# A change to a kernel

A Trainium2 kernel in Tile. Each change is traced through the code before it is run; then its result is given, and at the end why.

## The inputs

From the reference program:

~~~python
D_MODEL = 1024
BATCH = 1
SEQ = 256
DEPTH = 2
DEC_BATCH = 8
DEC_SEQ = 8
PAST_LEN = 2048
PAGE_SIZE = 128
GLA_HEADS = 4
GLA_DK = D_MODEL // 8
GLA_DV = D_MODEL // 4
GLA_GATE_RANK = 16
GLA_GATE_NORM = 16.0
GLA_CHUNK = 64
RWKV_HEAD = 64
RWKV_HEADS = D_MODEL // RWKV_HEAD
RWKV_WIDTH = RWKV_HEADS * RWKV_HEAD
RWKV_DECAY_LORA = 64
RWKV_A_LORA = 64
RWKV_G_LORA = 128
RWKV_GN_EPS = 64e-5
LRU_WIDTH = D_MODEL
LRU_BLOCKS = 8
LRU_BLOCK = LRU_WIDTH // LRU_BLOCKS
LRU_C = 8.0
CONV_W = 4
SSD_INNER = D_MODEL
SSD_HEADDIM = 64
SSD_HEADS = SSD_INNER // SSD_HEADDIM
SSD_GROUPS = 2
SSD_STATE = 128
SSD_CHUNK = 64
SSD_CONV_CH = SSD_INNER + 2 * SSD_GROUPS * SSD_STATE
D_FF = -(-8 * D_MODEL // (3 * 256)) * 256
NORM_EPS = 1e-6
GLA_COLS = 2 * GLA_HEADS * GLA_DK + 2 * GLA_HEADS * GLA_DV + GLA_GATE_RANK
RWKV_COLS = 3 * RWKV_WIDTH + RWKV_DECAY_LORA + RWKV_A_LORA + RWKV_G_LORA
IN0 = GLA_COLS + RWKV_COLS
MIX0 = GLA_HEADS * GLA_DV + RWKV_WIDTH
~~~

The reference program's inputs, by name, type and shape:

~~~text
x_prompt: float32 [1, 256, 1024]
x_sample: float32 [8, 8, 1024]
state_gla: float32 [8, 4, 128, 256]
state_rwkv: float32 [8, 16, 64, 64]
state_rwkv_shift: float32 [8, 3328]
state_lru: float32 [8, 1024]
state_lru_conv: float32 [8, 3, 1024]
state_ssd: float32 [8, 16, 64, 128]
state_ssd_conv: float32 [8, 3, 1536]
w_in0: float32 [1024, 6416]
gla_w_a2: float32 [16, 512]
gla_b_a: float32 [512]
gla_g_norm: float32 [256]
rwkv_mu: float32 [3328]
rwkv_w0: float32 [1024]
rwkv_w2: float32 [64, 1024]
rwkv_a0: float32 [1024]
rwkv_a2: float32 [64, 1024]
rwkv_g2: float32 [128, 1024]
rwkv_k_k: float32 [1024]
rwkv_k_a: float32 [1024]
rwkv_r_k: float32 [16, 64]
rwkv_ln_w: float32 [1024]
rwkv_ln_b: float32 [1024]
w_out0: float32 [2048, 1024]
w_in1: float32 [1024, 4624]
lru_conv_w: float32 [4, 1024]
lru_conv_b: float32 [1024]
lru_w_r: float32 [8, 128, 128]
lru_b_r: float32 [8, 128]
lru_w_i: float32 [8, 128, 128]
lru_b_i: float32 [8, 128]
lru_lambda: float32 [1024]
ssd_conv_w: float32 [4, 1536]
ssd_conv_b: float32 [1536]
ssd_dt_bias: float32 [16]
ssd_a_log: float32 [16]
ssd_d: float32 [16]
ssd_norm_w: float32 [1024]
w_out1: float32 [2048, 1024]
g_mix: float32 [2, 1024]
g_ffn: float32 [2, 1024]
w_ffn_gate: float32 [2, 1024, 2816]
w_ffn_up: float32 [2, 1024, 2816]
w_ffn_down: float32 [2, 2816, 1024]
g_final: float32 [1024]
~~~

## The kernel

This version passes the check below. Parts that the changes do not touch are left out, as marked.

~~~python
import math
from contextlib import ExitStack
import concourse.bass as bass
import concourse.tile as tile
from concourse import mybir
from concourse._compat import with_exitstack
from concourse.masks import make_identity
F32 = mybir.dt.float32
F32R = mybir.dt.float32r
I32 = mybir.dt.int32
AF = mybir.ActivationFunctionType
OP = mybir.AluOpType
AX = mybir.AxisListType
PSUM = bass.MemoryType.PSUM
P = 128
D = 1024
KD = 8
NP_ = 256
NS = 64
NT = 320
NB = 8
DFF = 2816
KF = DFF // P
R0 = 3088
GAMMA = math.exp(-0.5)
LNEXP = "natural_log_exp_and_others"
class Net:
    def __init__(self, ctx, tc, A, O):
        self.ctx, self.tc, self.nc, self.A, self.O = ctx, tc, tc.nc, A, O
        self.n = 0
        self.cst = ctx.enter_context(tc.tile_pool(name="cst", bufs=1))
        self.wp = ctx.enter_context(tc.tile_pool(name="wp", bufs=1))
        self.xp = ctx.enter_context(tc.tile_pool(name="xp", bufs=1))
        self.sp = ctx.enter_context(tc.tile_pool(name="sp", bufs=1))
        self.ps = ctx.enter_context(tc.tile_pool(name="ps", bufs=1, space=PSUM))
        self.dr = ctx.enter_context(tc.tile_pool(name="dr", bufs=1, space=bass.MemoryType.DRAM))
        self.NSP = 8
        self.wide, self.turn, self.nlo = False, 0, 0
        self.dq = self.nc.sync
        self.NACC, self.NMX, self.NBX = self.PS
    def nm(self, s):
        self.n += 1
        return f"{s}_{self.n}"
    def t(self, pool, shape, tag, bufs=1, dt=F32):
        bufs = self.BUFS.get(tag, bufs)
        return pool.tile(list(shape), dt, name=self.nm(tag), tag=tag, bufs=bufs)
    def acc(self):
        self.turn += 1
        return self.bx() if self.wide and self.turn % 5 in (1, 3) else self.t(self.ps, [P, 512], "acc", self.NACC)
    def mx(self):
        return self.t(self.ps, [P, 512], "mx", self.NMX)
    def bx(self):
        return self.t(self.ps, [P, 512], "bx", self.NBX) if self.NBX else self.mx()
    def traced(self):
        return self.nc.cur_bb.bb.instructions
    def after(self, start, ins):
        for i in self.traced()[start:]:
            if i.engine is not None:
                self.tc.add_manual_dep(i, ins.name, mybir.DependencyInfo(
                    mybir.DependencyClass.NoSync, mybir.DependencyReason.DATA), reason="order of the stages")
    def tables(self, name):
        t = self.traced()
        ins = next(i for i in reversed(t) if i.engine == mybir.EngineType.Activation)
        start = len(t)
        self.nc.scalar.preload_act_table_set(name)
        self.after(start, ins)
    def act(self, out, in_, f, scale=1.0, bias=None):
        if bias is None:
            self.nc.scalar.activation(out, in_, f, scale=scale)
        else:
            self.nc.scalar.activation(out, in_, f, scale=scale, bias=bias)
    def tt(self, out, a, b, op, eng=None):
        (eng or self.nc.vector).tensor_tensor(out, a, b, op=op)
    def stt(self, out, a, s, b, op0, op1):
        self.nc.vector.scalar_tensor_tensor(out, a, s, b, op0=op0, op1=op1)
    def mm(self, out, l, r, start=True, stop=True):
        self.nc.tensor.matmul(out, l, r, start=start, stop=stop)
    def tr(self, out, in_):
        k = in_.shape[0]
        self.nc.tensor.transpose(out, in_, self.ident[:k, :k])
    def sel(self, ap, pattern, base, cm, fill=0.0, op=None):
        self.nc.gpsimd.affine_select(out=ap, in_=ap, pattern=pattern, compare_op=op or OP.is_ge,
                                     fill=fill, base=base, channel_multiplier=cm)
# ... lines 84 to 100 left out
    def rows_in(self, out, rows):
        ps = self.mx()
        n = rows.shape[0]
        for r0 in range(0, n, P):
            k = min(P, n - r0)
            s = self.t(self.cst, [P, P], "rows", 3)
            self.dq.dma_start(out=s[:k], in_=rows[r0:r0 + k])
            self.tr(ps[:, r0:r0 + k], s[:k])
        self.nc.vector.tensor_copy(out, ps[:, :n])
    def rows_out(self, cols, *dst):
        n = cols.shape[1]
        for r0 in range(0, n, P):
            k = min(P, n - r0)
            ps = self.mx()
            self.tr(ps[:k, :P], cols[:, r0:r0 + k])
            s = self.t(self.cst, [P, P], "rows", 3)
            self.nc.vector.tensor_copy(s[:k], ps[:k, :P])
            for c0, rows in dst:
                lo, hi = max(r0, c0), min(r0 + k, c0 + rows.shape[0])
                if lo < hi:
                    self.dq.dma_start(out=rows[lo - c0:hi - c0], in_=s[lo - r0:hi - r0])
    def params(self, pool, tag, specs, dq=None):
        nc = self.nc
        rows = sum(s[2] for s in specs)
        raw = self.t(self.cst, [P, P], "rows", 3)
        at, r = {}, 0
# ... lines 127 to 130 left out
        ps = self.mx()
# ... lines 132 to 135 left out
    def spread(self, dst, src):
        self.nc.gpsimd.tensor_copy(dst[:, :, 0:8], src.rearrange("p (b t) -> p b t", t=8))
    def split(self, src, pool=False):
        s = self.t(self.sp, [P, 2, NT], "sp", self.NSP, F32R)
        self.act(s[:, 0, :], src, AF.Copy)
        self.tt(s[:, 1, :], src, s[:, 0, :].bitcast(F32), OP.subtract, self.nc.gpsimd if pool else None)
        return s
    def wraw(self, w, r0, nk, c0, nc_):
        raw = self.t(self.wp, [P, 8, P], "wraw", 3)
        self.nc.sync.dma_start(out=raw[:, :nk, :nc_],
                               in_=w[r0:r0 + nk * P, c0:c0 + nc_].rearrange("(k p) c -> p k c", p=P))
        return raw
    def wload(self, w, r0, nk, c0, nc_):
        raw = self.early.pop(0) if self.early else self.wraw(w, r0, nk, c0, nc_)
        res = []
        for k0 in range(0, nk, 4):
            n = min(4, nk - k0)
            hi, lo = (self.t(self.wp, [P, 4, P], t, 5, F32R)[:, :n, :nc_] for t in ("whi", "wlo"))
            r = raw[:, k0:k0 + n, :nc_]
            self.act(hi, r, AF.Copy)
            self.nlo += 1
            self.tt(lo, r, hi.bitcast(F32), OP.subtract, self.nc.gpsimd if not self.wide and self.nlo % self.PLO == 0 else None)
            res += [(hi[:, k], lo[:, k]) for k in range(n)]
        return res
    def lin(self, acc, w, r0, xs, c0, nc_=P, start=True, stop=True):
        n = len(xs)
        for k0 in range(0, n, 8):
            nk = min(8, n - k0)
            for k, (hi, lo) in enumerate(self.wload(w, r0 + k0 * P, nk, c0, nc_)):
                x = xs[k0 + k]
                a = start and k0 + k == 0
                z = stop and k0 + k == n - 1
                o = acc[:nc_, :NT]
                self.mm(o, hi, x[:, 0, :], a, False)
                self.mm(o, hi, x[:, 1, :], False, False)
                self.mm(o, lo, x[:, 0, :], False, z)
    def rstd(self, sq, n, eps, out):
        ps = self.mx()
        for i, s in enumerate(sq):
            self.mm(ps[:, :NT], self.ones, s, i == 0, i == len(sq) - 1)
        self.act(out, ps[:, :NT], AF.Ln, 1.0 / n, self.eps[eps])
        self.act(out, out, AF.Exp, -0.5)
    def sumsq(self, x, c, tmp, eng=None, tables=LNEXP):
        if c == 0:
            self.sq = []
        self.sq.append(tmp())
        self.act(self.sq[-1], x[:, c, :], AF.Square)
        if 0 < c < KD - 1:
            q = self.sq.pop()
            self.tt(self.sq[0], self.sq[0], q, OP.add, eng or self.nc.gpsimd)
        if c == KD - 2 and tables:
            self.tables(tables)
    def norm_r(self, sq=None):
        r = self.t(self.cst, [P, NT], "nr")
        self.rstd(sq or self.sq, D, 1e-6, r)
        return r
    def norm(self, tmp, x, g, r, room, first, when):
# ... lines 193 to 207 left out
        return h
    def proj(self, h, w, c0, n=P):
        a = self.acc()
        if h.first == 0:
            self.lin(a, w, 0, h.x, c0, n)
            return a[:n, :NT]
        h.first -= 1
        h.calls += 1
        self.lin(a, w, 0, h.raw, c0, n)
        t = h.tmp()[:n]
        self.tt(t, a[:n, :NT], h.r[:n], OP.mult)
        if h.calls == h.when:
            h.x = []
            for c in range(KD):
                y = self.t(self.sp, [P, NT], "hy", 2)
                self.stt(y, h.src[:, c, :], h.g[:, c:c + 1], h.r, OP.mult, OP.mult)
                h.x.append(self.split(y, c % 3 == 2 and not self.wide))
        return t
    def new_x(self):
        return self.t(self.xp, [P, KD, NT], "x")
    def load_x(self, pool):
        nc, A = self.nc, self.A
# ... lines 230 to 232 left out
        for hf in range(2):
# ... lines 234 to 240 left out
    def turn_x(self, raws):
        for c in range(KD):
            ps = self.acc()
            for g in range(3):
                r, n = raws[c // 4 * 3 + g]
                self.tr(ps[:, g * P:g * P + n], r[:n, c % 4 * P:(c % 4 + 1) * P])
            self.nc.vector.tensor_copy(self.x[:, c, :], ps[:, :NT])
    def ffn(self, layer, g, r, last=None, aside=None):
        nc, A = self.nc, self.A
        wg, wu, wd = (A[n][layer] for n in ('w_ffn_gate', 'w_ffn_up', 'w_ffn_down'))
        with self.tc.tile_pool(name=f"ffn{layer}", bufs=1, reuse_waits="tile") as p:
# ... lines 252 to 280 left out
    def out_proj(self, w, chunks, tmp, xd=None):
        for i in range(0, len(chunks), 8):
            xs = []
            for _, c in chunks[i:i + 8]:
                if c.tensor.name.startswith("gd"):
                    t = self.t(self.m0, [P, NT], "go", self.NGO)
                    self.nc.sync.dma_start(out=t, in_=c)
                    c = t
                xs.append(self.split(c))
            if xd is not None:
                self.x = self.new_x()
                self.nc.sync.dma_start(out=self.x, in_=xd)
                xd = None
            for m in range(KD):
                a = self.acc()
                self.lin(a, w, chunks[i][0], xs, m * P)
                self.tt(self.x[:, m, :], self.x[:, m, :], a[:, :NT], OP.add)
                if i + 8 >= len(chunks):
                    self.sumsq(self.x, m, tmp)
        return self.norm_r()
    def final(self, p, g):
        nc, O = self.nc, self.O
# ... lines 303 to 306 left out
        def chunk(c):
            y = self.t(p, [P, NT], "fy", 2)
            self.act(y, self.x[:, c, :], AF.Copy, g[:, c:c + 1])
            z = f.z = self.mx()
            for i, (c0, _) in enumerate(cols):
                self.tr(z[:, i * P:(i + 1) * P], y[:, c0:c0 + P])
            if c < KD - 1:
                nc.vector.tensor_copy(o[:, :, c * P:(c + 1) * P], z[:, :384].rearrange("p (i v) -> p i v", i=3))
# ... lines 315 to 335 left out
    def masks0(self, pool):
# ... lines 337 to 377 left out
        nc.gpsimd.memset(self.rst[:, NP_::8], 0.0)
    def mix_shift(self, acc, ch, dst):
        nc = self.nc
        m = self.prev[ch % 2]
        self.act(dst, acc, AF.Copy, self.omu[:, ch:ch + 1])
        self.act(m[:, 1:NT], acc[:, 0:NT - 1], AF.Copy, self.p0['mu'][:, ch:ch + 1])
        nc.vector.tensor_copy(self.shg[:, :, ch], acc[:, 255:NT:8])
        nc.gpsimd.tensor_copy(m[:, NP_::8], self.shT[:, :, ch])
        self.tt(dst, dst, m, OP.add, nc.gpsimd)
    def layer0(self):
        nc, A, O, tc = self.nc, self.A, self.O, self.tc
        with ExitStack() as cx:
            self.l0 = p = cx.enter_context(tc.tile_pool(name="l0", bufs=1, reuse_waits="tile"))
            self.m0 = cx.enter_context(tc.tile_pool(name="m0", bufs=1, reuse_waits="tile"))
# ... lines 392 to 419 left out
            W = A['w_in0']
# ... lines 421 to 431 left out
            G = self.gla_front(h, W)
# ... lines 433 to 448 left out
    def shift_out(self):
        v = lambda o: o.rearrange("b (c p) -> (b c) p", p=P)
        self.rows_out(self.shg.rearrange("p j c -> p (j c)"), (0, v(self.O[4])), (26, v(self.O[11])))
    PS = 3, 3, 2
    NG0, NGO = 7, 4
    PLO = 99999
    BUFS = {'AR': 2, 'BV': 2, 'wc': 2}
    def f1(self, role, bufs=1):
        return self.t(self.m0, [P, NT], role, bufs)
    def vp(self):
        return self.t(self.m0, [P, 384], "vp", 2)
    def b2(self):
        return self.t(self.m0, [P, 512], "b2", 4)
# ... lines 462 to 491 left out
    def rwkv_back(self, q):
        self.rwkv_sample(q)
        self.rwkv_inverse(q)
        self.rwkv_prompt(q)
        return self.rwkv_norm(q)
    def rwkv_pair(self, q, m, i, h, W, kr, kn):
# ... lines 498 to 504 left out
        for dst, ch in ((r, m), (v, 16 + m)):
# ... lines 506 to 508 left out
        self.dq.dma_start(out=wa[0:64], in_=self.A['rwkv_w2'][:, cs])
        self.dq.dma_start(out=wa[64:128], in_=self.A['rwkv_a2'][:, cs])
# ... lines 511 to 530 left out
        BK = self.t(self.m0, [P, 640], "BK", 2).rearrange("p (c a t) -> p c a t", c=5, a=2)
# ... lines 532 to 576 left out
    def solve(self, U, X, tmp, n):
        nc = self.nc
        r = U.shape[0]
        nc.gpsimd.memset(X, 0.0)
        Xf = X.rearrange("p a b -> p (a b)")
        nc.gpsimd.memset(Xf[:, 0::n + 1], 1.0)
        for i in range(n - 2, -1, -1):
            k = n - 1 - i
            t3 = tmp[:, :k * k].rearrange("p (c j) -> p c j", j=k)
            self.tt(t3, X[:, i + 1:, i + 1:].rearrange("p j c -> p c j"),
                    U[:, i, i + 1:].unsqueeze(1).to_broadcast([r, k, k]), OP.mult)
            nc.vector.tensor_reduce(X[:, i, i + 1:], t3, axis=AX.X, op=OP.add, negate=True)
    def rwkv_inverse_s(self, q):
# ... lines 590 to 592 left out
        U, X, T = t[:32, 512:576], t[:32, 576:640], t[:32, 640:704]
# ... lines 594 to 614 left out
    def rwkv_inverse(self, q):
        nc = self.nc
        A = self.t(self.m0, [P, 512], "UA", 1)
        T = self.t(self.m0, [P, 512], "T", 1)
        U = self.t(self.m0, [P, 16, 16], "U", 1)
        X = self.t(self.m0, [P, 16, 8], "X", 1)
# ... lines 621 to 654 left out
        DT = T[0:64].rearrange("p (h g t) -> p h g t", h=2, g=8)
# ... lines 656 to 704 left out
    def rwkv_sa(self, q, c, R):
        pair = [self.bx(), self.bx()]
        for m in range(2):
            for hh in range(2):
                hs = slice(hh * 64, hh * 64 + 64)
                self.mm(pair[hh][0:64, m * 64:m * 64 + 64], (q.Tt[hs, m, c, :] if c < 4 else q.Ts[hs, m, :]),
                        R[hs, m, :])
        for hh in range(2):
            hs, z = slice(hh * 64, hh * 64 + 64), pair[hh]
            self.act(q.SV[0:64, :, c, hs], z[0:64, :128].rearrange("p (m k) -> p m k", m=2), AF.Copy, -1.0)
    def rwkv_y(self, q, c, S):
        z = self.bx()
        for m in range(2):
            for hh in range(2):
                hs = slice(hh * 64, hh * 64 + 64)
                if S is not None:
                    self.mm(z[hs, m * 64:m * 64 + 64], S[hs, m, :], q.AR[hs, m, c, 1, :], m == 0, False)
        for m in range(2):
            for hh in range(2):
                hs = slice(hh * 64, hh * 64 + 64)
                self.mm(z[hs, m * 64:m * 64 + 64], q.SV[:, m, c, hs], q.G[:, m, c, hh, :], S is None and m == 0, m == 1)
        return z[:, :128].rearrange("p (m t) -> p m t", m=2)
    def rwkv_prompt(self, q):
        nc = self.nc
        S = None
        for c in range(4):
            R = q.BV[:, :, c, :]
            if c:
# ... lines 733 to 737 left out
                R = self.t(self.m0, [P, 2, 64], "rw", 2)
# ... lines 739 to 756 left out
            S = Sn
# ... lines 758 to 762 left out
        self.dq.dma_start(out=self.O[3][0, q.n * 4:q.n * 4 + 4].rearrange("h v k -> v h k"),
                            in_=o.rearrange("v (h k) -> v h k", k=64))
    def rwkv_sample(self, q):
        nc, A, O = self.nc, self.A, self.O
# ... lines 767 to 788 left out
        zz = z[:, :256].rearrange("p (m b a t) -> p m b a t", m=2, b=NB, a=2)
        RT = self.t(self.m0, [P, 2, 64], "rw", 2)
# ... lines 791 to 799 left out
        R = self.t(self.m0, [P, 2, 64], "rw", 2)
# ... lines 801 to 829 left out
    def rwkv_norm(self, q):
        nc, p0 = self.nc, self.p0
        yc, sq = (self.t(self.m0, [P, 2, NT], "fn", 2) for _ in range(2))
        for i in range(2):
            Y = q.BV[:, i].rearrange("p c t -> p (c t)")
# ... lines 835 to 878 left out
    def stack(self, src, first):
        t = self.g1_(F32R)
        v = t[:, :256].rearrange("p (b a t) -> p b a t", b=NB, a=4)
        hi, lo = (v[:, :, 0::2], v[:, :, 1::2]) if first else (v[:, :, 0:2], v[:, :, 2:4])
        s = src[:, NP_:NT].rearrange("p (b t) -> p b t", t=8)
        for a in range(2):
            self.act(hi[:, :, a], s, AF.Copy)
        for a in range(2):
            self.tt(lo[:, :, a], s, hi[:, :, 0].bitcast(F32), OP.subtract)
        return t
    def g1_(self, dt=F32):
        return self.t(self.m0, [P, NT], "gg", self.NG0, dt)
    def gla_front(self, h, W):
        nc, A, O, p0 = self.nc, self.A, self.O, self.p0
# ... lines 893 to 896 left out
        self.dq.dma_start(out=a2, in_=A['gla_w_a2'])
        self.act(al, self.proj(h, W, 2048, 16), AF.Copy)
        b = self.t(self.m0, [P, 4, NT], "gb")
        M = [self.g1_() for _ in range(4)]
# ... lines 901 to 914 left out
    def gla_head(self, i, G, h, W):
        nc, A, O = self.nc, self.A, self.O
# ... lines 917 to 929 left out
        QZ = self.QZ[i % 2]
# ... lines 931 to 938 left out
        PT = self.PT[i % 2]
# ... lines 940 to 973 left out
        S = [None]
# ... lines 975 to 987 left out
        self.dq.dma_start(out=O[2][0, i], in_=S[4])
        o = [self.t(self.m0, [P, NT], "go", self.NGO) for _ in range(2)]
        Z = [self.mx(), self.mx()]
# ... lines 991 to 1064 left out
    def masks1(self, pool):
        nc = self.nc
        self.mk1p, self.mk1s = self.t(pool, [P, 64], "mk1p"), self.t(pool, [64, 64], "mk1s")
        nc.gpsimd.memset(self.mk1p, 1.0)
        nc.gpsimd.memset(self.mk1s, 1.0)
        for b in (0, 64):
            self.sel(self.mk1p[b:b + 64], [[1, 64]], 0, -1)
        self.sel(self.mk1s, [[1, 64]], 0, -1)
        self.sel(self.mk1s.rearrange("p (b t) -> p b t", t=8), [[-8, 8], [0, 8]], 0, 1)
        self.last = []
        for r in (63, 127):
            t = self.t(pool, [P, P], f"last{r}")
            nc.gpsimd.memset(t, 1.0)
            self.sel(t, [[0, P]], -r, 1)
            self.sel(t, [[0, P]], r, -1)
            self.last.append(t)
        m = self.t(pool, [P, 4], "mk32")
        nc.gpsimd.memset(m, 1.0)
# ... lines 1083 to 1088 left out
        nc.gpsimd.memset(self.rs16[:, NP_::8], 0.0)
        self.idr1 = self.t(pool, [P, P], "idr1", 1, F32R)
        nc.vector.tensor_copy(self.idr1, self.ident)
    def g1(self, dt=F32):
        return self.t(self.m1, [P, NT], "g1", self.NG1, dt)
    LS, LM, CP, LC = 0, 0, 0, 0
    TB = 'n'
    CE_, NXP = 0, 3
    XC0, XCF, XC1 = 1, 3, 3
    ORD = 's0A4B'
    NG1, NS4, L1F, FF = 10, 13, 4, 4
    def s4(self):
        return self.t(self.m1, [P, 1024], "s4", self.NS4)
    def conv(self, acc, ch, n, w, b, st, out):
        nc = self.nc
        E = self.CE_ and nc.gpsimd or nc.vector
        tap = lambda j: w[:, j * n + ch:j * n + ch + 1]
        v = lambda t, m: t.rearrange("p (b j c) -> p b j c", j=3, c=n)[:, :, :, ch]
        x, y = self.cx[ch % 3], self.t(self.m1, [P, 347], "cy", self.NXP)
        xs, ys = (t[:, 259:].rearrange("p (b t) -> p b t", t=11) for t in (x, y))
        E.tensor_copy(xs[:, :, 0:3], v(st[0], 8))
        self.act(x[:, 3:259], acc[:, 0:NP_], AF.Copy)
        self.act(xs[:, :, 3:], acc[:, NP_:NT].rearrange("p (b t) -> p b t", t=8), AF.Copy)
        after = v(st[1], 9)
        nc.gpsimd.tensor_copy(after[:, 0:8], xs[:, :, 8:])
        nc.gpsimd.tensor_copy(after[:, 8], x[:, 256:259])
        self.act(y[:, :344], x[:, :344], AF.Identity, tap(0), b[:, ch:ch + 1])
        for j in (1, 2):
            self.stt(y[:, :344], x[:, j:j + 344], tap(j), y[:, :344], OP.mult, OP.add)
        self.stt(out[:, :NP_], x[:, 3:259], tap(3), y[:, :NP_], OP.mult, OP.add)
        self.stt(out[:, NP_:].rearrange("p (b t) -> p b t", t=8), xs[:, :, 3:], tap(3), ys[:, :, 0:8], OP.mult, OP.add)
    def conv_states(self, state, n, tag):
        st = self.t(self.l1, [P, 24 * n], tag + "i")
        self.rows_in(st, state.rearrange("b j (c p) -> (b j c) p", p=P))
        return st, self.t(self.l1, [P, 27 * n], tag + "o")
    def conv_out(self, st, n, prompt, sample):
        r = lambda o: o.rearrange("b j (c p) -> (b j c) p", p=P)
        self.rows_out(st[1], (0, r(sample)), (24 * n, r(prompt)))
    def layer1_prep(self, _):
        nc, A, O, tc = self.nc, self.A, self.O, self.tc
        p = self.l1
        rows = lambda n: A[n].rearrange("(n p) -> n p", p=P)
        flat = lambda n: A[n].rearrange("a (n p) -> (a n) p", p=P)
        p1 = self.params(p, "p1", [('lw', flat('lru_conv_w'), 32), ('lb', rows('lru_conv_b'), 8),
                                   ('br', A['lru_b_r'], 8), ('bi', A['lru_b_i'], 8),
                                   ('lam', rows('lru_lambda'), 8)])
        p1.update(self.params(p, "p2", [('sw', flat('ssd_conv_w'), 48), ('sb', rows('ssd_conv_b'), 12),
                                        ('nw', rows('ssd_norm_w'), 8)]))
        self.p1 = p1
# ... lines 1138 to 1141 left out
        nl, pl = self.t(p, [P, 8], "nl"), self.t(p, [P, 8], "pl")
        with tc.tile_pool(name="spl", bufs=1, reuse_waits="tile") as q:
            nc.vector.tensor_scalar(nl, p1['lam'], -1.0, None, op0=OP.mult)
            self.softplus(lambda r, n: self.t(q, [r, n], 'spl', 3), pl, nl)
        nc.vector.tensor_scalar(nl, pl, -4.0, None, op0=OP.mult)
        nc.vector.tensor_scalar(pl, pl, 4.0, None, op0=OP.mult)
        self.nl, self.pl = nl, pl
        v16 = self.t(p, [16, 2], "v16")
        for i, n in enumerate(('ssd_dt_bias', 'ssd_a_log')):
            self.dq.dma_start(out=v16[:, i:i + 1], in_=A[n].rearrange("(h a) -> h a", a=1))
        self.act(v16[:, 1:2], v16[:, 1:2], AF.Exp)
        nc.vector.tensor_scalar(v16[:, 1:2], v16[:, 1:2], -1.0, None, op0=OP.mult)
        self.v16 = v16
        self.dcol = self.t(p, [P, 8], "dcol")
        for hh in range(2):
            self.dq.dma_start(out=self.dcol[hh * 64:hh * 64 + 64],
                                in_=A['ssd_d'].rearrange("(m a) -> a m", a=2)[hh].partition_broadcast(64))
        self.lpad = self.conv_states(A['state_lru_conv'], 8, "lst")
        self.spad = self.conv_states(A['state_ssd_conv'], 12, "sst")
        self.lsT, self.lsg = self.t(p, [P, 8, 8], "lsT"), self.t(p, [P, 9, 8], "lsg")
        self.rows_in(self.lsT.rearrange("p b n -> p (b n)"), A['state_lru'].rearrange("b (n p) -> (b n) p", p=P))
    def layer1(self, r):
        nc, A, O, tc = self.nc, self.A, self.O, self.tc
        with ExitStack() as cx:
            self.m1 = cx.enter_context(tc.tile_pool(name="m1", bufs=1, reuse_waits="tile"))
            room = []
            for _ in range(8):
                room.append(self.t(self.m1, [P, 1024], "s4", self.NS4, F32R)[:, :640].rearrange("p (a t) -> p a t", a=2))
            h = self.norm(self.g1, self.x, self.g['m1'], r, lambda: room.pop(0), self.L1F, self.XC1 + 1)
            self.cx = [self.t(self.m1, [P, 347], f"cx{i}") for i in range(3)]
            for x in self.cx:
                nc.gpsimd.memset(x[:, 0:3], 0.0)
            W = A['w_in1']
            ssd, lru = [], []
            s = self.ssd_dt(h, W)
            for k in self.ORD:
                if k in '04':
                    lru += self.lru_front(int(k), h, W)
                elif k == 's':
                    self.ssd_front(s, h, W)
                else:
                    ssd += self.ssd_back(s, h, W, ("AB".index(k),), lambda n: self.lru_gate(n, lru[n], h, W))
            return self.out_proj(A['w_out1'], [(0, c) for c in lru] + [(1024, c) for c in ssd], self.g1)
    def lru_front(self, n0, h, W):
        nc, A, p1 = self.nc, self.A, self.p1
        E = self.t(self.m1, [P, 4, NT], "lre", 1)
        ai = []
        for k in range(4):
            n = n0 + k
            col = lambda t: t[:, n:n + 1]
            a = self.proj(h, W, 1024 + n * P)
            xc = self.g1()
            self.conv(a, n, 8, p1['lw'], p1['lb'], self.lpad, xc)
            th = []
            for nm_, b in (('lru_w_r', self.hbr), ('lru_w_i', self.hbi)):
                w = self.t(self.m1, [P, P], "lrw", 2)
                self.dq.dma_start(out=w, in_=A[nm_][n])
                z = self.mx()
                self.mm(z[:, :NT], w, xc)
                t = self.g1()
                self.act(t, z[:, :NT], AF.Tanh, 0.5, col(b))
                th.append(t)
            r, i = th
            av, e = self.g1(), E[:, k, :]
            self.act(av, r, AF.Exp, col(self.nl), col(self.nl))
            self.act(r, r, AF.Tanh, col(self.pl), col(self.pl))
            self.act(e, av, AF.Square)
            self.stt(e, e, 1.0, r, OP.add, OP.mult)
            self.stt(i, i, 1.0, xc, OP.add, OP.mult)
            ai.append((av, i))
        self.act(E, E, AF.Sqrt, 0.25)
        res = []
        for k in range(4):
            n = n0 + k
            av, i = ai[k]
            self.tt(i, i, E[:, k, :], OP.mult, nc.gpsimd)
            t8 = self.t(self.m1, [P, 8], "t8", 2)
            self.tt(t8, av[:, NP_::8], self.lsT[:, :, n], OP.mult)
            self.tt(i[:, NP_::8], i[:, NP_::8], t8, OP.add)
            nc.vector.memset(av[:, NP_::8], 0.0)
            hs = self.t(self.l1, [P, NT], "mo", 8)
            nc.vector.tensor_tensor_scan(hs, av, i, 0.0, op0=OP.mult, op1=OP.add)
            nc.vector.tensor_copy(self.lsg[:, :, n], hs[:, 255:NT:8])
            res.append(hs)
        return res
    def lru_gate(self, n, hs, h, W):
        x, s = self.g1(), self.g1()
        self.act(x, self.proj(h, W, n * P), AF.Copy)
        self.act(s, x, AF.Square)
        self.stt(s, s, 1.0 / 0.044715, x, OP.add, OP.mult)
        self.act(s, s, AF.Tanh, 0.044715 * math.sqrt(2.0 / math.pi))
        self.stt(s, s, 1.0, x, OP.add, OP.mult)
        self.stt(hs, s, 0.5, hs, OP.mult, OP.mult)
    def layer1_states(self, _):
        O = self.O
        self.conv_out(self.lpad, 8, O[6], O[13])
        self.conv_out(self.spad, 12, O[8], O[15])
        v = lambda o: o.rearrange("b (n p) -> (b n) p", p=P)
        self.rows_out(self.lsg.rearrange("p j n -> p (j n)"), (0, v(O[5])), (8, v(O[12])))
    def ssd_dt(self, h, W):
        nc, A, O, p1 = self.nc, self.A, self.O, self.p1
        q = type("Ssd", (), {})()
        pl = self.m1
        R = self.t(pl, [96, NT], "R3")
# ... lines 1246 to 1249 left out
        ps = self.mx()
# ... lines 1251 to 1257 left out
        ps = self.mx()
# ... lines 1259 to 1276 left out
        csd, ecd, dwd = (self.t(self.dr, s, n) for s, n in (([5, 16, 64], "csd"), ([16, NT], "ecd"), ([16, NS], "dwd")))
        self.dq.dma_start(out=csd.rearrange("c h t -> h c t"), in_=cs.rearrange("h (c t) -> h c t", t=64))
        self.dq.dma_start(out=ecd, in_=ec)
        self.dq.dma_start(out=dwd, in_=dw)
        q.L = [self.s4().rearrange("p (h t) -> p h t", t=64) for _ in range(2)]
        q.Ls = self.s4()[:64].rearrange("p (h t) -> p h t", t=64)
        for c2 in range(2):
            for g in range(2):
                self.dq.dma_start(out=q.L[g][c2 * 64:c2 * 64 + 64].rearrange("p h t -> p (h t)"),
                                    in_=csd[2 * g + c2].rearrange("h t -> (h t)").partition_broadcast(64))
        self.dq.dma_start(out=q.Ls.rearrange("p h t -> p (h t)"),
                            in_=csd[4].rearrange("h t -> (h t)").partition_broadcast(64))
        q.CE, q.DW = self.t(pl, [P, 8, NT], "CE"), self.t(pl, [P, 8, NS], "DW")
        for m in range(8):
            for hh in range(2):
                r = slice(hh * 64, hh * 64 + 64)
                self.dq.dma_start(out=q.CE[r, m, :], in_=ecd[2 * m + hh].partition_broadcast(64))
                self.dq.dma_start(out=q.DW[r, m, :], in_=dwd[2 * m + hh].partition_broadcast(64))
        ps = self.mx()
        for g, n in ((0, P), (1, P), (2, 64)):
            self.tr(ps[:n, g * 96:g * 96 + 96], R[:, g * P:g * P + n])
        TK = self.t(pl, [P, 3, 96], "TK")
        nc.vector.tensor_copy(TK[:, 0:2], ps[:, :192].rearrange("p (g c) -> p g c", g=2))
        nc.vector.tensor_copy(TK[:64, 2], ps[:64, 192:288])
        ps = self.mx()
        for c in range(4):
            self.mm(ps[:, c * 16:c * 16 + 16], self.last[c % 2], TK[:, c // 2, 32:48])
        dec = self.t(pl, [P, 4, 16], "dec")
        self.act(dec, ps[:, :64].rearrange("p (c h) -> p c h", c=4), AF.Exp)
        for x, tk, r in ((q.L[0], TK[:, 0, 32:48], P), (q.L[1], TK[:, 1, 32:48], P), (q.Ls, TK[:64, 2, 32:48], 64)):
            self.tt(x, x, tk.unsqueeze(2).to_broadcast([r, 16, 64]), OP.subtract, self.LS and nc.gpsimd)
            (nc.gpsimd if self.LM else nc.vector).tensor_scalar(x, x, 0.0, None, op0=OP.min)
            self.act(x, x, AF.Exp)
        q.TK, q.dec = TK, dec
        return q
    def ssd_front(self, q, h, W):
        nc, A, O, p1 = self.nc, self.A, self.O, self.p1
        pl, TK, dec = self.m1, q.TK, q.dec
        def silu(ch, pool, tag, bufs):
            a = self.proj(h, W, 3072 + ch * P)
            y = self.g1()
            self.conv(a, ch, 12, p1['sw'], p1['sb'], self.spad, y)
            o = self.t(pool, [P, NT], tag, bufs)
            self.act(o, y, AF.Silu)
            return o
        B, q.C = [], []
        for gr in range(2):
            B.append(silu(8 + gr, pl, "bc", 4))
            q.C.append(silu(10 + gr, pl, "bc", 4))
        for gr in range(2):
            z = self.mx()
            for c in range(4):
                o = slice((c % 2) * 64, (c % 2) * 64 + 64)
                t = slice(c * 64, c * 64 + 64)
                self.mm(z[o, (c // 2) * 64:(c // 2) * 64 + 64], B[gr][:, t], q.C[gr][:, t])
            self.mm(z[0:64, 128:192], B[gr][:, NP_:], q.C[gr][:, NP_:])
            cb = self.g1()
            hs = slice(gr * 8, gr * 8 + 8)
            for g in range(2):
                self.tt(cb[:, g * 64:g * 64 + 64], z[:, g * 64:g * 64 + 64], self.mk1p, OP.mult)
                self.tt(q.L[g][:, hs], q.L[g][:, hs], cb[:, g * 64:g * 64 + 64].unsqueeze(1).to_broadcast([P, 8, 64]),
                        OP.mult, self.LC and nc.gpsimd)
            self.tt(cb[:64, 128:192], z[:64, 128:192], self.mk1s, OP.mult)
            self.tt(q.Ls[:, hs], q.Ls[:, hs], cb[:64, 128:192].unsqueeze(1).to_broadcast([64, 8, 64]), OP.mult,
                    self.LC and nc.gpsimd)
        BT = self.t(pl, [P, 2, 2, P], "BT")
        z = self.mx()
        for gr in range(2):
            for g in range(2):
                self.tr(z[:, (gr * 2 + g) * P:(gr * 2 + g + 1) * P], B[gr][:, g * P:(g + 1) * P])
        self.act(BT, z.rearrange("p (a g s) -> p a g s", a=2, g=2), AF.Copy)
        q.Bx = []
        for gr in range(2):
            s = self.stack1(B[gr][:, NP_:], False)
            z = self.t(self.ps, [P, 512], "mx", self.NMX, F32R)
            for g in range(2):
                nc.tensor.transpose(z[:, g * P:(g + 1) * P], s[:, g * P:(g + 1) * P], self.idr1)
            x = self.t(pl, [P, 2, 4, P], "Bx", 2, F32R)
            b = self.g1()
            self.act(b[:, :256], z[:, :256].bitcast(F32), AF.Copy)
            for g in range(2):
                self.tt(x[:, g], b[:, g * P:(g + 1) * P].unsqueeze(1).to_broadcast([P, 4, P]),
                        self.mk32.unsqueeze(2).to_broadcast([P, 4, P]), OP.mult, nc.gpsimd)
            q.Bx.append(x)
        q.xs = [silu(m, pl, "xs", 8) for m in range(8)]
        q.XD = [self.s4().rearrange("p (h e) -> p h e", e=64) for _ in range(3)]
        XW = [self.s4().rearrange("p (h e) -> p h e", e=64) for _ in range(2)]
        for g, n in ((0, P), (1, P), (2, 64)):
            for hf in range(2):
                z = self.mx()
                for m in range(4):
                    self.tr(z[:n, m * P:(m + 1) * P], q.xs[hf * 4 + m][:, g * P:g * P + n])
                hs = slice(hf * 8, hf * 8 + 8)
                self.tt(q.XD[g][:n, hs], z[:n].rearrange("p (h e) -> p h e", e=64),
                        TK[:n, g, hs].unsqueeze(2).to_broadcast([n, 8, 64]), OP.mult)
                if g < 2:
                    self.tt(XW[g][:, hs], q.XD[g][:, hs],
                            TK[:, g, 64 + hf * 8:72 + hf * 8].unsqueeze(2).to_broadcast([P, 8, 64]), OP.mult,
                            nc.gpsimd)
        q.S = [None]
        for c2 in range(2):
            new = [self.s4().rearrange("p (h e) -> p h e", e=64) for _ in range(2)]
            for gr in range(2):
                pair = [self.mx(), self.mx()]
                hs = slice(gr * 8, gr * 8 + 8)
                for x in range(2):
                    r = slice(x * 64, x * 64 + 64)
                    self.mm(pair[x], BT[r, gr, c2, :], XW[c2][r, hs].rearrange("p h e -> p (h e)"))
                for x in range(2):
                    c, S, zz = 2 * c2 + x, new[x], pair[x].rearrange("p (h e) -> p h e", e=64)
                    if c:
                        old = new[0] if x else q.S[-1]
                        self.tt(S[:, hs], old[:, hs], dec[:, c, hs].unsqueeze(2).to_broadcast([P, 8, 64]), OP.mult,
                                nc.gpsimd)
                        self.tt(S[:, hs], S[:, hs], zz, OP.add)
                    else:
                        self.act(S[:, hs], zz, AF.Copy)
            q.S += new
        S = q.S.pop()
        o = self.s4().rearrange("p (m s) -> p m s", m=8)
        for hf in range(2):
            z = self.mx()
            for m in range(4):
                mm_ = hf * 4 + m
                self.tr(z[:, m * P:(m + 1) * P], S[:, 2 * mm_:2 * mm_ + 2].rearrange("p h e -> p (h e)"))
            self.act(o[:, hf * 4:hf * 4 + 4], z.rearrange("p (m s) -> p m s", m=4), AF.Copy)
        self.dq.dma_start(out=O[7][0].rearrange("(m a) e s -> (a e) m s", a=2), in_=o)
        return q
    def stack1(self, s, first):
        t = self.g1(F32R)
        v = t[:, :256].rearrange("p (b a t) -> p b a t", b=NB, a=4)
        hi, lo = (v[:, :, 0::2], v[:, :, 1::2]) if first else (v[:, :, 0:2], v[:, :, 2:4])
        s = s.rearrange("p (b t) -> p b t", t=8)
        for a in range(2):
            self.act(hi[:, :, a], s, AF.Copy)
        for a in range(2):
            self.tt(lo[:, :, a], s, hi[:, :, 0].bitcast(F32), OP.subtract)
        return t
    def ssd_back(self, q, h, W, groups, aside=None):
        out = []
        for gr in groups:
            ys, ss = [], None
            q.CZ = self.t(self.m1, [P, 8, 32], "cz", 1)
            self.nc.gpsimd.memset(q.CZ, 0.0)
            self.spread(q.CZ, q.C[gr][:, NP_:])
            for m in range(gr * 4, gr * 4 + 4):
                y = self.ssd_pair(q, m, h, W)
                ys.append(y)
                if aside:
                    aside(m)
                sq = self.g1()
                self.act(sq, y, AF.Square)
                if ss is None:
                    ss = sq
                else:
                    self.tt(ss, ss, sq, OP.add, self.nc.gpsimd)
            r = self.g1()
            if 's' in self.TB:
                self.tables(LNEXP)
            self.rstd([ss], 512, 1e-5, r)
            for m, y in zip(range(gr * 4, gr * 4 + 4), ys):
                self.stt(y, y, self.p1['nw'][:, m:m + 1], r, OP.mult, OP.mult)
            out += ys
        return out
    def ssd_pair(self, q, m, h, W):
        nc, A, O = self.nc, self.A, self.O
        gr = m // 4
        N = self.s4().rearrange("p (b s) -> p b s", b=NB)
        self.dq.dma_start(out=N, in_=A['state_ssd'][:, 2 * m:2 * m + 2].rearrange("b a e s -> (a e) b s"))
        T = self.s4().rearrange("p (b s) -> p b s", b=NB)
        for hf in range(2):
            z = self.mx()
            for b in range(4):
                self.tr(z[:, b * P:(b + 1) * P], N[:, hf * 4 + b, :])
            self.act(T[:, hf * 4:hf * 4 + 4], z.rearrange("p (b s) -> p b s", b=4), AF.Copy)
        I = self.mx()
        for c in range(1, 4):
            self.mm(I[:, c * 64:c * 64 + 64], q.S[c][:, 2 * m:2 * m + 2].rearrange("p h e -> p (h e)"),
                    q.C[gr][:, c * 64:c * 64 + 64], c == 1, False)
        z = self.mx()
        for hf in range(2):
            for b in range(4):
                self.mm(z[32 * b:32 * b + 32, hf * P:(hf + 1) * P], q.CZ[:, hf * 4 + b, :], T[:, hf * 4 + b, :],
                        hf == 0, hf == 1)
        yt = self.g1()
        self.act(yt[:, :256], z[:, :256], AF.Copy)
        for hf in range(2):
            c0 = NP_ + hf * 32
            self.mm(I[:, c0:c0 + 32], yt[:, hf * P:(hf + 1) * P], self.pick.rearrange("p b t -> p (b t)"), False, hf == 1)
        E, F = self.mx(), self.mx()
        for hh in range(2):
            o = slice(hh * 64, hh * 64 + 64)
            hd = 2 * m + hh
            for c in range(4):
                r = slice((c % 2) * 64, (c % 2) * 64 + 64)
                self.mm((E, F)[c % 2][o, c * 64:c * 64 + 64], q.XD[c // 2][r, hd, :], q.L[c // 2][r, hd, :])
            self.mm(E[o, NP_:NT], q.XD[2][:64, hd, :], q.Ls[:, hd, :])
        xw = self.g1()
        self.tt(xw[:, :NS], q.xs[m][:, NP_:], q.DW[:, m, :], OP.mult)
        y = q.xs[m]
        t = self.g1()
        self.tt(t[:, 64:NT], I[:, 64:NT], q.CE[:, m, 64:NT], OP.mult)
        d = self.dcol[:, m:m + 1]
        nc.vector.tensor_scalar(y[:, 0:64], q.xs[m][:, 0:64], d, None, op0=OP.mult)
        self.stt(y[:, 64:NT], q.xs[m][:, 64:NT], d, t[:, 64:NT], OP.mult, OP.add)
        v = lambda x, a, n: x[:, :NT].rearrange("p (c t) -> p c t", t=64)[:, a:a + 2 * n - 1:2, :]
        self.tt(v(y, 0, 3), v(y, 0, 3), v(E, 0, 3), OP.add)
        self.tt(v(y, 1, 2), v(y, 1, 2), v(F, 1, 2), OP.add)
        s = self.stack1(xw[:, :NS], True)
        z = self.t(self.ps, [P, 512], "mx", self.NMX, F32R)
        for g in range(2):
            nc.tensor.transpose(z[:, g * P:(g + 1) * P], s[:, g * P:(g + 1) * P], self.idr1)
        st = self.g1(F32R)
        self.act(st[:, :256], z[:, :256], AF.Copy)
        for g in range(2):
# ... lines 1492 to 1497 left out
        self.dq.dma_start(out=O[14][:, 2 * m:2 * m + 2].rearrange("b a e s -> (a e) b s"), in_=N)
# ... lines 1499 to 1504 left out
def body(ctx, tc, A, O):
    n = Net(ctx, tc, A, O)
    with tc.tile_pool(name="xin", bufs=1) as p:
# ... lines 1508 to 1517 left out
    n.l1 = ctx.enter_context(tc.tile_pool(name="l1", bufs=1, reuse_waits="tile"))
# ... lines 1519 to 1521 left out
_INS = ['x_prompt', 'x_sample', 'state_gla', 'state_rwkv', 'state_rwkv_shift', 'state_lru', 'state_lru_conv',
# ... lines 1523 to 1527 left out
_OUTS = [(1, 256, 1024), (8, 8, 1024),
         (1, 4, 128, 256), (1, 16, 64, 64), (1, 3328), (1, 1024), (1, 3, 1024), (1, 16, 64, 128), (1, 3, 1536),
         (8, 4, 128, 256), (8, 16, 64, 64), (8, 3328), (8, 1024), (8, 3, 1024), (8, 16, 64, 128), (8, 3, 1536)]
def kernel(**inputs):
# ... lines 1532 to 1535 left out
    arrays, A, O = {}, {}, []
    for name in _INS:
        a = _np.ascontiguousarray(inputs[name])
        arrays[f"in_{name}_dram"] = a
        A[name] = nc.dram_tensor(f"in_{name}_dram", a.shape, mybir.dt.from_np(a.dtype), kind="ExternalInput").ap()
    for i, shape in enumerate(_OUTS):
        O.append(nc.dram_tensor(f"out_{i}_dram", shape, F32, kind="ExternalOutput").ap())
# ... lines 1543 to 1547 left out
~~~

## The check

Each version is built for the chip and then run in the instruction-level simulator with its race detector on. The run must end, and the outputs must be finite and agree with the reference within bounds. A version can fail by a data race, a semaphore race, a deadlock, NaN or inf, wrong values, a read of memory that it has not written, or a refusal by the build. The simulator fills memory that was never written with NaN and refuses most reads of bytes that still belong to an earlier tile. Tile gives a tile its slot at its first write; tiles of one tag take their slots in the order in which the code first writes them, while other ready work may be reordered; a deadlock over slots is found when the kernel is built.

## Change 1, to the kernel above

~~~diff
--- before.py
+++ after.py
@@ -1095,7 +1095,7 @@
     TB = 'n'
     CE_, NXP = 0, 3
     XC0, XCF, XC1 = 1, 3, 3
-    ORD = 's0A4B'
+    ORD = 's0At4B'
     NG1, NS4, L1F, FF = 10, 13, 4, 4
     def s4(self):
         return self.t(self.m1, [P, 1024], "s4", self.NS4)
@@ -1179,6 +1179,9 @@
                     lru += self.lru_front(int(k), h, W)
                 elif k == 's':
                     self.ssd_front(s, h, W)
+                    self.ssd_half(s, 0, h, W)
+                elif k == 't':
+                    self.ssd_half(s, 1, h, W)
                 else:
                     ssd += self.ssd_back(s, h, W, ("AB".index(k),), lambda n: self.lru_gate(n, lru[n], h, W))
             return self.out_proj(A['w_out1'], [(0, c) for c in lru] + [(1024, c) for c in ssd], self.g1)
@@ -1309,37 +1312,22 @@
             self.act(x, x, AF.Exp)
         q.TK, q.dec = TK, dec
         return q
+    def ssd_in(self, h, W, ch, pool, tag, bufs):
+        a = self.proj(h, W, 3072 + ch * P)
+        y = self.g1()
+        self.conv(a, ch, 12, self.p1['sw'], self.p1['sb'], self.spad, y)
+        o = self.t(pool, [P, NT], tag, bufs)
+        self.act(o, y, AF.Silu)
+        return o
     def ssd_front(self, q, h, W):
-        nc, A, O, p1 = self.nc, self.A, self.O, self.p1
-        pl, TK, dec = self.m1, q.TK, q.dec
-        def silu(ch, pool, tag, bufs):
-            a = self.proj(h, W, 3072 + ch * P)
-            y = self.g1()
-            self.conv(a, ch, 12, p1['sw'], p1['sb'], self.spad, y)
-            o = self.t(pool, [P, NT], tag, bufs)
-            self.act(o, y, AF.Silu)
-            return o
-        B, q.C = [], []
+        nc, pl = self.nc, self.m1
+        silu = lambda *a: self.ssd_in(h, W, *a)
+        q.B, q.C = [], []
+        B = q.B
         for gr in range(2):
             B.append(silu(8 + gr, pl, "bc", 4))
             q.C.append(silu(10 + gr, pl, "bc", 4))
-        for gr in range(2):
-            z = self.mx()
-            for c in range(4):
-                o = slice((c % 2) * 64, (c % 2) * 64 + 64)
-                t = slice(c * 64, c * 64 + 64)
-                self.mm(z[o, (c // 2) * 64:(c // 2) * 64 + 64], B[gr][:, t], q.C[gr][:, t])
-            self.mm(z[0:64, 128:192], B[gr][:, NP_:], q.C[gr][:, NP_:])
-            cb = self.g1()
-            hs = slice(gr * 8, gr * 8 + 8)
-            for g in range(2):
-                self.tt(cb[:, g * 64:g * 64 + 64], z[:, g * 64:g * 64 + 64], self.mk1p, OP.mult)
-                self.tt(q.L[g][:, hs], q.L[g][:, hs], cb[:, g * 64:g * 64 + 64].unsqueeze(1).to_broadcast([P, 8, 64]),
-                        OP.mult, self.LC and nc.gpsimd)
-            self.tt(cb[:64, 128:192], z[:64, 128:192], self.mk1s, OP.mult)
-            self.tt(q.Ls[:, hs], q.Ls[:, hs], cb[:64, 128:192].unsqueeze(1).to_broadcast([64, 8, 64]), OP.mult,
-                    self.LC and nc.gpsimd)
-        BT = self.t(pl, [P, 2, 2, P], "BT")
+        BT = q.BT = self.t(pl, [P, 2, 2, P], "BT")
         z = self.mx()
         for gr in range(2):
             for g in range(2):
@@ -1358,50 +1346,58 @@
                 self.tt(x[:, g], b[:, g * P:(g + 1) * P].unsqueeze(1).to_broadcast([P, 4, P]),
                         self.mk32.unsqueeze(2).to_broadcast([P, 4, P]), OP.mult, nc.gpsimd)
             q.Bx.append(x)
-        q.xs = [silu(m, pl, "xs", 8) for m in range(8)]
-        q.XD = [self.s4().rearrange("p (h e) -> p h e", e=64) for _ in range(3)]
-        XW = [self.s4().rearrange("p (h e) -> p h e", e=64) for _ in range(2)]
+        q.xs = []
+        q.XD, q.S = ([self.s4().rearrange("p (h e) -> p h e", e=64) for _ in range(3)] for _ in range(2))
+    def ssd_half(self, q, gr, h, W):
+        nc, O, TK, dec = self.nc, self.O, q.TK, q.dec
+        hs = slice(gr * 8, gr * 8 + 8)
+        z = self.mx()
+        for c in range(4):
+            o = slice((c % 2) * 64, (c % 2) * 64 + 64)
+            t = slice(c * 64, c * 64 + 64)
+            self.mm(z[o, (c // 2) * 64:(c // 2) * 64 + 64], q.B[gr][:, t], q.C[gr][:, t])
+        self.mm(z[0:64, 128:192], q.B[gr][:, NP_:], q.C[gr][:, NP_:])
+        cb = self.g1()
+        hs = slice(gr * 8, gr * 8 + 8)
+        for g in range(2):
+            self.tt(cb[:, g * 64:g * 64 + 64], z[:, g * 64:g * 64 + 64], self.mk1p, OP.mult)
+            self.tt(q.L[g][:, hs], q.L[g][:, hs], cb[:, g * 64:g * 64 + 64].unsqueeze(1).to_broadcast([P, 8, 64]),
+                    OP.mult, self.LC and nc.gpsimd)
+        self.tt(cb[:64, 128:192], z[:64, 128:192], self.mk1s, OP.mult)
+        self.tt(q.Ls[:, hs], q.Ls[:, hs], cb[:64, 128:192].unsqueeze(1).to_broadcast([64, 8, 64]), OP.mult,
+                self.LC and nc.gpsimd)
+        q.xs += [self.ssd_in(h, W, m, self.m1, "xs", 8) for m in range(gr * 4, gr * 4 + 4)]
+        XW, last = (self.s4().rearrange("p (g h e) -> p g h e", g=2, e=64) for _ in range(2))
+        o = last[:, 1].rearrange("p h e -> p (h e)").rearrange("p (m s) -> p m s", m=4)
+        St = [s[:, hs] for s in q.S] + [last[:, 0]]
         for g, n in ((0, P), (1, P), (2, 64)):
-            for hf in range(2):
-                z = self.mx()
-                for m in range(4):
-                    self.tr(z[:n, m * P:(m + 1) * P], q.xs[hf * 4 + m][:, g * P:g * P + n])
-                hs = slice(hf * 8, hf * 8 + 8)
-                self.tt(q.XD[g][:n, hs], z[:n].rearrange("p (h e) -> p h e", e=64),
-                        TK[:n, g, hs].unsqueeze(2).to_broadcast([n, 8, 64]), OP.mult)
-                if g < 2:
-                    self.tt(XW[g][:, hs], q.XD[g][:, hs],
-                            TK[:, g, 64 + hf * 8:72 + hf * 8].unsqueeze(2).to_broadcast([P, 8, 64]), OP.mult,
-                            nc.gpsimd)
-        q.S = [None]
-        for c2 in range(2):
-            new = [self.s4().rearrange("p (h e) -> p h e", e=64) for _ in range(2)]
-            for gr in range(2):
-                pair = [self.mx(), self.mx()]
-                hs = slice(gr * 8, gr * 8 + 8)
-                for x in range(2):
-                    r = slice(x * 64, x * 64 + 64)
-                    self.mm(pair[x], BT[r, gr, c2, :], XW[c2][r, hs].rearrange("p h e -> p (h e)"))
-                for x in range(2):
-                    c, S, zz = 2 * c2 + x, new[x], pair[x].rearrange("p (h e) -> p h e", e=64)
-                    if c:
-                        old = new[0] if x else q.S[-1]
-                        self.tt(S[:, hs], old[:, hs], dec[:, c, hs].unsqueeze(2).to_broadcast([P, 8, 64]), OP.mult,
-                                nc.gpsimd)
-                        self.tt(S[:, hs], S[:, hs], zz, OP.add)
-                    else:
-                        self.act(S[:, hs], zz, AF.Copy)
-            q.S += new
-        S = q.S.pop()
-        o = self.s4().rearrange("p (m s) -> p m s", m=8)
-        for hf in range(2):
             z = self.mx()
             for m in range(4):
-                mm_ = hf * 4 + m
-                self.tr(z[:, m * P:(m + 1) * P], S[:, 2 * mm_:2 * mm_ + 2].rearrange("p h e -> p (h e)"))
-            self.act(o[:, hf * 4:hf * 4 + 4], z.rearrange("p (m s) -> p m s", m=4), AF.Copy)
-        self.dq.dma_start(out=O[7][0].rearrange("(m a) e s -> (a e) m s", a=2), in_=o)
-        return q
+                self.tr(z[:n, m * P:(m + 1) * P], q.xs[gr * 4 + m][:, g * P:g * P + n])
+            self.tt(q.XD[g][:n, hs], z[:n].rearrange("p (h e) -> p h e", e=64),
+                    TK[:n, g, hs].unsqueeze(2).to_broadcast([n, 8, 64]), OP.mult)
+            if g < 2:
+                self.tt(XW[:, g], q.XD[g][:, hs],
+                        TK[:, g, 64 + gr * 8:72 + gr * 8].unsqueeze(2).to_broadcast([P, 8, 64]), OP.mult, nc.gpsimd)
+        for c2 in range(2):
+            pair = [self.mx(), self.mx()]
+            for x in range(2):
+                r = slice(x * 64, x * 64 + 64)
+                self.mm(pair[x], q.BT[r, gr, c2, :], XW[r, c2].rearrange("p h e -> p (h e)"))
+            for x in range(2):
+                c, zz = 2 * c2 + x, pair[x].rearrange("p (h e) -> p h e", e=64)
+                S = St[c]
+                if c:
+                    self.tt(S, St[c - 1], dec[:, c, hs].unsqueeze(2).to_broadcast([P, 8, 64]), OP.mult,
+                            nc.gpsimd)
+                    self.tt(S, S, zz, OP.add)
+                else:
+                    self.act(S, zz, AF.Copy)
+        z = self.mx()
+        for m in range(4):
+            self.tr(z[:, m * P:(m + 1) * P], last[:, 0, 2 * m:2 * m + 2].rearrange("p h e -> p (h e)"))
+        self.act(o, z.rearrange("p (m s) -> p m s", m=4), AF.Copy)
+        self.dq.dma_start(out=O[7][0][hs].rearrange("(m a) e s -> (a e) m s", a=2), in_=o)
     def stack1(self, s, first):
         t = self.g1(F32R)
         v = t[:, :256].rearrange("p (b a t) -> p b a t", b=NB, a=4)
@@ -1451,7 +1447,7 @@
             self.act(T[:, hf * 4:hf * 4 + 4], z.rearrange("p (b s) -> p b s", b=4), AF.Copy)
         I = self.mx()
         for c in range(1, 4):
-            self.mm(I[:, c * 64:c * 64 + 64], q.S[c][:, 2 * m:2 * m + 2].rearrange("p h e -> p (h e)"),
+            self.mm(I[:, c * 64:c * 64 + 64], q.S[c - 1][:, 2 * m:2 * m + 2].rearrange("p h e -> p (h e)"),
                     q.C[gr][:, c * 64:c * 64 + 64], c == 1, False)
         z = self.mx()
         for hf in range(2):
~~~

### Trace

1. Hunks in order.
 - `ORD` becomes `'s0At4B'`.
 - `layer1`: `'s'` also calls `ssd_half(s, 0, ...)`, and `'t'` calls `ssd_half(s, 1, ...)`.
 - `silu` becomes the method `ssd_in`. `ssd_front` keeps B, C, BT and Bx, and stores `q.B` and `q.BT`. The CB products move out.
 - `q.XD` and `q.S` are three `s4` tiles each, made in `ssd_front`. `ssd_half` takes two more `s4` tiles, `XW` and `last`, and does the CB masking, four `xs`, XD, the state recurrence and the O[7] store for eight heads.
 - `ssd_pair` reads `q.S[c - 1]`.

2. Does the loop send every key correctly? The keys are s, 0, A, t, 4, B. `'t'` meets its own branch before the `else`, so `"AB".index` sees only A and B. At A, `aside(m)` uses `lru[0..3]`, filled by key 0. At B it uses `lru[4..7]`, filled by key 4. `ssd_front` no longer returns `q`, but the caller ignored that value. Order is sound.

3. Are names bound in what remains of `ssd_front`? The kept lines use `nc`, `pl`, `B`, `q.C`, `BT`, `self.idr1` and `self.mk32`. `B = q.B` aliases the list that is then appended to. The lambda passes `(8 + gr, pl, "bc", 4)` to `ssd_in(h, W, ch, pool, tag, bufs)`, so the arguments line up. `p1`, `TK` and `dec` are not used there any more. `ssd_half` binds `nc, O, TK, dec`. Its `o` is first a slice in the CB loop, then rebound to the view of `last`, and no later loop assigns it. `last` is local and distinct from `self.last`.

4. Do the thirteen `s4` slots hold? `room` takes eight. With `L1F` 4 and `when` 4, `proj` reads `h.raw` for dt, B0, C0 and B1, rebuilds `h.x` through `self.split` (tag `sp`), and C1 uses those. The body of `norm` is left out, but this sequence of calls is unaltered. While raw lives: 8 + `q.L` 2 + `q.Ls` 1 = 11. After it is released, three remain.
 In half 0 the first writes come in this order: XD[0], XW, XD[1], XD[2], S0, S1, S2, last. The peak is 3 + 3 + 1 + 3 + 1 = 11. The old code made 3 + 3 + 2 + 4 + 1 = 13 of these tiles in all, not all live at once.
 After half 0 nine tiles stay (L, Ls, XD, S). Each pair of A takes N and T, giving 11, with two slots over. Half 1 needs XW and last again, and B's pairs need N and T.
 Could first-write order jam it? Half 1's XW needs `q.XD[0][:, 8:16]`, which depends on `xs[4..7]`, not on anything of B. N of pair 4 follows `last`, whose producer chain (XW, matmuls, S2) is earlier code. Half 0's `XW` and `last` end with it, and the nine kept plus N and T make 11 of 13, so no cycle closes.

5. Do the other tags hold? `xs` has 8 buffers and is filled 4 + 4; A's results stay in the first four until `out_proj`, as `y = q.xs[m]` is in place. `bc` has 4 buffers for B0, C0, B1, C1, of which half 1 still reads B1 and C1; nobody else takes that tag. `BT` is one tile, made once.
 For `g1` (10): half 0 uses `cb` and one `y` per channel, none held past the half. Half 1 starts after A, whose `sq`, `ss` and `r` end in the `stt` on `ys`. `lru_front(4)` then needs eight (av, i) plus xc and r, as before, with nothing of half 1 still needed by later code.
 `mx` (3): a half holds one `z`, or a `pair` of two, and each is evacuated.

6. Shapes. `XW` and `last` are [128,1024] viewed as g=2, h=8, e=64. `XW[r, c2]` is [64,8,64], flattened to 512 columns, one bank. `last[:, 1]` is [128,8,64], flattened to 512 and split as m=4, s=128. `last[:, 0, 2m:2m+2]` for m=0..3 gives 128 columns from heads 0–1 to 6–7. `O[7][0][hs]` is [8,64,128]; `(a e) m s` is 128 by 4 by 128, matching `o`. Halves 0 and 1 store to heads 0–7 and 8–15, disjoint.

7. Does the recurrence give the same values? For gr=0, c=0: `self.act(S, zz, AF.Copy)` into S0. c=1: S1 = dec[1]·S0 + zz. c=2: S2 from `St[1]`, where the old code used `q.S[-1]`, that is S1. c=3: `last[:, 0]` from `St[2]`. Old `q.S` after the pop was [None, S0, S1, S2], and `ssd_pair` read index c. New `q.S` is [S0, S1, S2] with index c−1; c runs 1..3, so indices 0..2. The printed lines have no other reader of `q.S`. Lines 1492–1497 and 1499–1504 are left out and stay undecided.

8. Is anything read before it is written? A reads heads `hd` 0..7 in `q.XD`, `q.L`, `q.Ls` and `q.S`, and `xs[0..3]`: all written by half 0. B reads heads 8..15 and `xs[4..7]`, written by half 1. `q.XD[2][:64]` is written for n=64 and read with `[:64]`. The exponentials in L for heads 8..15 come from `ssd_dt` over all sixteen, and half 1 multiplies them once by its own `cb`. No head is masked twice: `hs` differs by half. Later writes into tiles that A already reads touch other columns, and Tile orders the accesses that conflict.

9. Does the changed channel order upset `conv`? Channels now run 8, 10, 9, 11, 0–3, then lru 0–3, then 4–7, then lru 4–7. `self.cx[ch % 3]` is rewritten whole except columns 0–2, which stay zero. `st[1]` columns are per channel, and `layer1_states` outputs them; where it is called is left out. `self.early` is popped in order of loads. The loads up to `xs[3]` are unchanged, and `wraw` has only 3 buffers, so a prefetch that reached past eight loads could not be held.

10. Engine rules. `tensor_tensor` on GpSimd takes S, `St[c - 1]` and `dec`, and for XW takes XD and TK: all SBUF, as the PSUM skill page on GpSimd requires. `zz` for c 1 to 3 and the transposed `z` of `xs` go to VectorE with one PSUM input each. Are row tiles mixed in one bank? `pair[0]` and `pair[1]` are separate banks for rows 0–63 and 64–127, respecting the skill's warning on different row tiles. In the CB bank each start clears bits over its quadrants, but every output is a single matmul, so nothing accumulates and data stay.

11. Weighing. No fault followed from any step. The riskiest new access is half 1's in-place writing of L, XD and S tiles while A's results rely on the other heads; `hs = slice(gr * 8, gr * 8 + 8)` closes it, and the slot count of 11 out of 13 closes the deadlock question. The expectation is a pass, with a little doubt left for the unseen lines of `ssd_pair` and `norm`.

Verdict before the run: it passes the check (chance of passing: 90 in 100).

### Result

The version passed the check. It also gave the right result on a Trainium2 chip.

## Why change 1 passed

A near version deadlocked:

~~~text
DeadlockException: Deadlock detected!
Tile cz_2297_11355 (needed by I-11356, InstMemset from kernel.py::1414) is waiting for a slot of tag 'cz' of pool 'm1' (bufs=1); all of that tag's slots are held by cz_2050_10162.
Tile s4_2052_10167 (needed by I-10173, InstActivation from kernel.py::69) is waiting for a slot of tag 's4' of pool 'm1' (bufs=13); all of that tag's slots are held by s4_1851_9267, s4_1852_9268, s4_1853_9269, s4_1925_9607, s4_1926_9608, s4_1927_9609, s4_1928_9610, s4_1929_9611, s4_1930_9612, s4_1931_9613, s4_1932_9614, s4_1933_9615, s4_2051_10165.
[cut]
~~~

From that version to this one (the hunks that bear on the fault; one other is left out):

~~~diff
--- before.py
+++ after.py
@@ -1348,5 +1348,5 @@
             q.Bx.append(x)
         q.xs = []
-        q.XD, q.XW, q.S = ([self.s4().rearrange("p (h e) -> p h e", e=64) for _ in range(n)] for n in (3, 2, 4))
+        q.XD, q.S = ([self.s4().rearrange("p (h e) -> p h e", e=64) for _ in range(3)] for _ in range(2))
     def ssd_half(self, q, gr, h, W):
         nc, O, TK, dec = self.nc, self.O, q.TK, q.dec
@@ -1368,4 +1368,7 @@
                 self.LC and nc.gpsimd)
         q.xs += [self.ssd_in(h, W, m, self.m1, "xs", 8) for m in range(gr * 4, gr * 4 + 4)]
+        XW, last = (self.s4().rearrange("p (g h e) -> p g h e", g=2, e=64) for _ in range(2))
+        o = last[:, 1].rearrange("p h e -> p (h e)").rearrange("p (m s) -> p m s", m=4)
+        St = [s[:, hs] for s in q.S] + [last[:, 0]]
         for g, n in ((0, P), (1, P), (2, 64)):
             z = self.mx()
@@ -1381,18 +1384,17 @@
             for x in range(2):
                 r = slice(x * 64, x * 64 + 64)
-                self.mm(pair[x], q.BT[r, gr, c2, :], q.XW[c2][r, hs].rearrange("p h e -> p (h e)"))
+                self.mm(pair[x], q.BT[r, gr, c2, :], XW[r, c2].rearrange("p h e -> p (h e)"))
             for x in range(2):
                 c, zz = 2 * c2 + x, pair[x].rearrange("p (h e) -> p h e", e=64)
-                S = q.S[c]
+                S = St[c]
                 if c:
-                    self.tt(S[:, hs], q.S[c - 1][:, hs], dec[:, c, hs].unsqueeze(2).to_broadcast([P, 8, 64]), OP.mult,
+                    self.tt(S, St[c - 1], dec[:, c, hs].unsqueeze(2).to_broadcast([P, 8, 64]), OP.mult,
                             nc.gpsimd)
-                    self.tt(S[:, hs], S[:, hs], zz, OP.add)
+                    self.tt(S, S, zz, OP.add)
                 else:
-                    self.act(S[:, hs], zz, AF.Copy)
-        o = self.s4()[:, :512].rearrange("p (m s) -> p m s", m=4)
+                    self.act(S, zz, AF.Copy)
         z = self.mx()
         for m in range(4):
-            self.tr(z[:, m * P:(m + 1) * P], q.S[3][:, gr * 8 + 2 * m:gr * 8 + 2 * m + 2].rearrange("p h e -> p (h e)"))
+            self.tr(z[:, m * P:(m + 1) * P], last[:, 0, 2 * m:2 * m + 2].rearrange("p h e -> p (h e)"))
         self.act(o, z.rearrange("p (m s) -> p m s", m=4), AF.Copy)
         self.dq.dma_start(out=O[7][0][hs].rearrange("(m a) e s -> (a e) m s", a=2), in_=o)
~~~

The easiest place to break was `"s4"`, with `NS4` 13, because any tile filled half by half must stay alive from key `s` through key `t`, across all of A.

In this version those tiles are `q.L` 2, `q.Ls` 1, and `q.XD` and `q.S` at 3 each: 9. `ssd_pair` must hold N and T together, since N is kept until its store to `O[14]` near the end of the pair, after T is written and read. That makes 11 of 13. The line that keeps it so is `XW, last = (self.s4()...)` inside `ssd_half`: both tiles pack one group's eight heads, `last` also carries the output `o`, and both end with the half.

The near version made `q.XD, q.XW, q.S` in `ssd_front` with `n in (3, 2, 4)`, written per `hs` in both halves. So 3 + 9 = 12 tiles lived through A. Its message fits: three early holders, nine from s4_1925 to s4_1933, then s4_2051, likely N, in the last slot. s4_2052, needed by InstActivation I-10173, is likely T. N is kept for its store, which the code writes after T's copy, and the nine wait for half 1, later in the code. The `cz` line likely follows from that: group B's tile waits for group A's.

The rule, from the message and the code: a tag's live tiles may not exceed its `bufs`.

The trace in hindsight. The forecast was right. Step 4 decided it. Its counts hold on recounting, and 13 for the old code is, as it says, the number of tiles made and not a peak of live ones: 8 + 2 + 1 = 11 while the raw tiles live, 3 + 3 + 1 + 3 + 1 = 11 in half 0, nine kept, eleven with N and T. Step 5's ten `g1` tiles also recount: at the fourth channel, six kept plus xc, r, i and av. 

Step 4 rested on the left-out bodies of `norm` and part of `ssd_dt`, step 7 on left-out lines of `ssd_pair`, and step 9 on unseen uses of `self.early` and the call of `layer1_states`. The pass settles these for the simulator, and the chip run also gave the right result.

To carry over. When a stage is split into halves with other work between them, count per tag the tiles written before that work and still read or written after it as live through that work, then add the tiles it needs at once, and compare the sum with `bufs`.
